# Tensor-engine semaphore bookkeeping: which matmuls and transposes take counts back, and starting credits from the evacuators

A Trainium2 kernel in Tile, reviewed for correctness before it was run.

## The reference

~~~python
import numpy as np
def setup_inputs():
    batch, heads, seq, dim = 8, 8, 512, 64
    return {
        "q": np.random.randn(batch, heads, seq, dim).astype(np.float32),
        "k": np.random.randn(batch, heads, seq, dim).astype(np.float32),
    }
def reference(q: np.ndarray, k: np.ndarray) -> np.ndarray:
    scale = 1.0 / np.sqrt(q.shape[-1])
    return (np.einsum('bhqd,bhkd->bhqk', q, k) * scale).astype(np.float32)
import numpy as _np_drawn
_drawn = setup_inputs
def setup_inputs():
    _np_drawn.random.seed(56809997)
    return _drawn()
~~~

## The kernel before

This version passed the check below.

~~~python
import concourse.bass as bass
import concourse.tile as tile
from concourse import bass_utils, mybir
def kernel_body(
    tc: tile.TileContext,
    q: bass.AP,
    k: bass.AP,
    out: bass.AP,
):
    nc = tc.nc
    B, H, S, D = q.shape
    scale = 1.0 / (D ** 0.5)
    P = 128
    UNITS = B // 2
    N = H
    M = P // (2 * H)
    R = S // M
    J = R // 2
    RO = 8
    U = S // RO
    JP = J // 2
    JJ = J // RO // 2
    W = 8
    IW = W // JJ
    TILES = N // 2
    CHUNKS = 4
    PAIRS = RO
    KEYS = M * 2 * J
    QUERIES = RO * P
    SPARE = N
    f32 = mybir.dt.float32
    bf16 = mybir.dt.bfloat16
    mult = mybir.AluOpType.mult
    names = ["first", "cast", "ready", "moved", "zeroed", "ident", "turn", "pe_act", "pe_dve",
             "act", "dve", "out", "next", "fixed", "second"]
    sem = {name: nc.alloc_semaphore(name) for name in names}
    load_sems = [nc.alloc_semaphore(f"load{n}") for n in range(2 * UNITS)]
    halves = [load_sems[0], nc.alloc_semaphore("load0b")]
    store_sems = [nc.alloc_semaphore(f"store{n}") for n in range(3)]
    ALL = CHUNKS * UNITS
    q_r = q.rearrange("(v b) g (m j) d -> v (b g m) (j d)", b=2, j=R)
    k_r = k.rearrange("(v b) g (m j) d -> v (b g m) (j d)", b=2, j=R)
    out_r = out.rearrange("(v b) (t x h) (u i) k -> (v b t) (h u) x (i k)", b=2, x=2, h=2, i=RO)
    bigs = [nc.alloc_sbuf_tensor(f"big{n}", [P, 2, RO, S], f32)[:] for n in range(3)]
    xb = nc.alloc_sbuf_tensor("xb", [P, 10 * W, 2, D, 2], bf16)[:]
    xs = nc.alloc_sbuf_tensor("xs", [P, 2 * W, 2, D, 2], bf16)[:]
    kq = nc.alloc_sbuf_tensor("kq", [P, 4 + 2 * SPARE, KEYS + QUERIES], bf16)[:]
    identity = nc.alloc_sbuf_tensor("identity", [P, P], f32)[:]
    tp = nc.alloc_psum_tensor("tp", [P, W, P], f32)[:]
    pss = [nc.alloc_psum_tensor(f"ps{n}", [P, 2, S], f32)[:] for n in range(3)]
    def half(h):
        return slice(h * D, (h + 1) * D)
    keys = kq[:, :, :KEYS]
    qz = kq[:, :, KEYS:].rearrange("p n (i c) -> p n i c", i=RO)
    kqw = kq.bitcast(f32)
    kw = kqw[:, :, :KEYS // 2].rearrange("p n (m s j) -> p n m s j", m=M, s=2)
    qw = kqw[:, :, KEYS // 2:].rearrange("p n (i c) -> p n i c", i=RO)
    xbw = xb.bitcast(f32).rearrange("p w s d e -> p w (s d e)")
    xsw = xs.bitcast(f32).rearrange("p w s d e -> p w (s d e)")
    pe = nc.tensor
    def place(v):
        return (0, 4 + SPARE, 4, 4 + SPARE)[v]
    def slot(c):
        return c if c < CHUNKS else c - 2 if c < 3 * CHUNKS else c - 3 * CHUNKS
    def xf(v):
        return bigs[(0, 1, 2, 1)[v]].rearrange("p x i k -> p (x i k)").rearrange(
            "p (x s c) -> p x s c", x=2, s=2)
    def store_buffer(g):
        return bigs[(0, 2, 1)[g % 3]]
    def rows(v, x):
        return (k_r, q_r)[x][v].rearrange("p (s c) -> p s c", s=2)
    def load(v, x):
        nc.sync.dma_start(out=xf(v)[:, x], in_=rows(v, x)).then_inc(load_sems[2 * v + x], 16)
    for s, queue in enumerate((nc.sync, nc.scalar)):
        first_load = queue.dma_start(out=xf(0)[:, 0, s], in_=rows(0, 0)[:, s]
                                     ).then_inc(halves[s], 16)
        tc.no_tile_sem_insts.add(first_load.ins.name)
    tc.close()
    tc.compile()
    for n in range(1, 2 * (UNITS - 1)):
        load(n // 2, n % 2)
    nc.sync.sem_inc(sem["next"], 1)
    for x in range(2):
        nc.sync.wait_ge(sem["cast"], 1 + x)
        load(UNITS - 1, x)
    for g in range(ALL):
        nc.sync.wait_ge(sem["out"], 2 * g + 2)
        nc.sync.dma_start(out=out_r[g], in_=store_buffer(g).rearrange("p x i k -> p x (i k)")
                          ).then_inc(store_sems[g % 3], 16)
        if g < ALL - 1:
            if g < 2:
                nc.sync.wait_ge(sem["cast"], 3 + g)
            else:
                nc.sync.wait_ge(store_sems[(g + 1) % 3], 16 * ((g + 1) // 3))
            if g == 1:
                nc.sync.wait_ge(sem["second"], 1)
            elif g > 1:
                nc.sync.wait_ge(sem["fixed"], g - 1)
            nc.sync.sem_inc(sem["next"], 1)
    for n in range(3):
        nc.sync.wait_ge(store_sems[n], 16 * len(range(n, ALL, 3)))
    nc.gpsimd.memset(identity, 0.0).then_inc(sem["ident"], 1)
    nc.gpsimd.wait_ge(sem["ident"], 1)
    nc.gpsimd.affine_select(out=identity, in_=identity, compare_op=mybir.AluOpType.not_equal,
                            fill=1.0, base=0, pattern=[[-1, P]], channel_multiplier=1
                            ).then_inc(sem["ident"], 1)
    for v in range(UNITS):
        for x in range(2):
            if v or x:
                nc.gpsimd.wait_ge(load_sems[2 * v + x], 16)
            if v == UNITS - 1 and x == 0:
                nc.gpsimd.wait_ge(sem["turn"], CHUNKS)
            w0 = slot(v * CHUNKS + 2 * x) * W
            to = xs if v == 1 and x == 0 else xb[:, w0:w0 + JP]
            for s in range(2):
                if v == x == 0:
                    nc.gpsimd.wait_ge(halves[s], 16)
                src = xf(v)[:, x, s]
                dst = to[:, :, s]
                if x == 0:
                    src = src.rearrange("p (j e d) -> p j e d", e=2, d=D)
                    dst = dst.rearrange("p j d e -> p j e d")
                else:
                    src = src.rearrange("p (j e i d) -> p j e i d", e=2, i=RO, d=D)
                    dst = dst.rearrange("p (i j) d e -> p j e i d", i=RO)
                cast = nc.gpsimd.tensor_copy(out=dst, in_=src)
                if v == 1 and x == 1 and s == 0:
                    cast.then_inc(sem["cast"], 1)
            if v == 0:
                cast.then_inc(sem["first"], 1)
            elif v == 1 and x == 0:
                cast.then_inc(sem["ready"], 2)
            elif x == 1:
                cast.then_inc(sem["cast"], 1)
    def fill(c):
        nc.gpsimd.wait_ge(sem["turn"], c - 1)
        nc.gpsimd.tensor_copy(
            out=xs[:, c % 2 * W:(c % 2 + 1) * W].rearrange("p w s d e -> p (w s d e)"),
            in_=xb[:, slot(c) * W:(slot(c) + 1) * W].rearrange("p w s d e -> p (w s d e)")
        ).then_inc(sem["ready"], 1)
    def fix(copy, g):
        v, t = divmod(g, TILES)
        n = place(v) + 2 * t
        return copy(out=kq[:, g % 2 * 2:g % 2 * 2 + 2].rearrange("p n c -> p (n c)"),
                    in_=kq[:, n:n + 2].rearrange("p n c -> p (n c)"))
    fill(CHUNKS + 2)
    for g in range(3, ALL):
        if g + CHUNKS < ALL:
            fill(g + CHUNKS)
        if g % TILES == 0:
            nc.gpsimd.wait_ge(sem["moved"], 2 * (g // TILES + 1))
        nc.gpsimd.wait_ge(sem["pe_dve"], PAIRS // 2 * (g - 1))
        fix(nc.gpsimd.tensor_copy, g).then_inc(sem["fixed"], 1)
    first = [tp] + [ps.rearrange("p w (c k) -> p (w c) k", k=P) for ps in pss]
    waits = [("next", 1, True), None, None, ("act", 1, False), ("dve", 1, False),
             ("act", 2, False), ("dve", 2, True), ("act", 3, True)]
    def turn(src, dst, take=False):
        for w in range(W):
            if take and w == 0:
                pe.wait_ge(sem["ready"], 1)
            ins = pe.transpose(out=dst[:, w], identity=identity, in_=src[:, w])
            if take and w == 0:
                ins.then_inc(sem["ready"], -1)
        ins.then_inc(sem["turn"], 1)
    def scores(t, p):
        x, i = p // 4, p % 4 * 2
        n = 2 * t + x
        for w in range(2):
            if w == 0 and waits[p]:
                name, count, off = waits[p]
                pe.wait_ge(sem[name], count)
            ins = pe.matmul(out=pss[p % 3][:, w, :], lhsT=qz[:, n, i + w], rhs=keys[:, n],
                            start=True, stop=True)
            if w == 0 and waits[p] and off:
                ins.then_inc(sem[name], -count)
        ins.then_inc(sem["pe_dve" if p % 2 else "pe_act"], 1)
    pe.wait_ge(sem["ident"], 2)
    for c in range(CHUNKS):
        if c % 2 == 0:
            pe.wait_ge(sem["first"], c // 2 + 1)
        turn(xbw[:, c * W:(c + 1) * W], first[c])
    pe.wait_ge(sem["moved"], 2)
    with pe.Fori(0, ALL // 2) as two:
        for t in range(2):
            for p in range(3):
                scores(t, p)
            with pe.If(two < (ALL - CHUNKS) // 2):
                turn(xsw[:, t * W:(t + 1) * W], tp, True)
            for p in range(3, PAIRS):
                scores(t, p)
    def move(copy, c, s, tile_):
        v, t = divmod(c, CHUNKS)
        n0 = place(v)
        h0 = t % 2 * W
        if t < 2:
            src = tile_[half(s)].rearrange("d j (n h m) -> d h n m j", n=N, h=2)
        else:
            src = tile_[half(s)].rearrange("d (i jj) (n h m) -> d h i n m jj", jj=JJ, n=N, h=2)
            h0 = t % 2 * IW
        for h in range(2):
            if t < 2:
                dst = kw[half(h), n0:n0 + N, :, s, h0:h0 + W]
            else:
                dst = qw[half(h), n0:n0 + N, h0:h0 + IW, h * U // 2:(h + 1) * U // 2].rearrange(
                    "d n i (m s jj) -> d s i n m jj", s=2, jj=JJ)[:, s]
            last = copy(out=dst, in_=src[:, h])
        if t == CHUNKS - 1:
            last.then_inc(sem["moved"], 1)
    def evacuator(engine, copy, scaled, parity, done, freed):
        if parity:
            for n in range(2):
                engine.memset(qz[:, n * (2 + SPARE):(n + 1) * (2 + SPARE)], 0.0
                              ).then_inc(sem["zeroed"], 1)
        for c in range(CHUNKS):
            engine.wait_ge(sem["turn"], c + 1)
            if c == 2:
                engine.wait_ge(sem["zeroed"], 2)
            move(copy, c, parity, first[c])
        count = 0
        for g in range(ALL):
            o = store_buffer(g)
            for p in range(parity, PAIRS, 2):
                x, i = p // 4, p % 4 * 2
                count += 1
                engine.wait_ge(done, count)
                ins = scaled(o[:, x, i:i + 2, :], pss[p % 3])
                if p >= PAIRS - 2:
                    ins.then_inc(sem["out"], 1)
                elif p != 5:
                    ins.then_inc(freed, 1)
                c = g + CHUNKS
                if p in (1, 2) and c < ALL:
                    engine.wait_ge(sem["turn"], c + 1)
                    move(copy, c, parity, tp)
            if g == 0 and not parity:
                engine.wait_ge(sem["pe_dve"], PAIRS // 2)
                fix(copy, 2).then_inc(sem["second"], 1)
    evacuator(nc.scalar, nc.scalar.copy,
              lambda o, ps: nc.scalar.mul(out=o, in_=ps, mul=scale),
              0, sem["pe_act"], sem["act"])
    evacuator(nc.vector, nc.vector.tensor_copy,
              lambda o, ps: nc.vector.tensor_scalar(out=o, in0=ps, scalar1=scale, scalar2=None,
                                                    op0=mult),
              1, sem["pe_dve"], sem["dve"])
_INS = ['q', 'k']
_OUTS = [((8, 8, 512, 512), 'float32')]
def kernel(**inputs):
    import numpy as _np
    import concourse.bacc as _bacc
    import concourse.tile as _tile
    from concourse import mybir as _mybir
    from concourse.bass_utils import run_bass_kernel_spmd as _run
    nc = _bacc.Bacc("TRN2", target_bir_lowering=False, num_devices=1)
    arrays, args = {}, []
    for name in _INS:
        a = _np.ascontiguousarray(inputs[name])
        if a.dtype.kind in "iu":
            a = a.astype(_np.int64)
        arrays[f"in_{name}_dram"] = a
        args.append(nc.dram_tensor(f"in_{name}_dram", a.shape, _mybir.dt.from_np(a.dtype), kind="ExternalInput").ap())
    for i, (shape, dtype) in enumerate(_OUTS):
        dt = _mybir.dt.from_np(_np.dtype(dtype))
        args.append(nc.dram_tensor(f"out_{i}_dram", shape, dt, kind="ExternalOutput").ap())
    with _tile.TileContext(nc) as tc:
        kernel_body(tc, *args)
    r = _run(nc, [arrays], core_ids=[0])
    got = tuple(r.results[0][f"out_{i}_dram"] for i in range(len(_OUTS)))
    return got[0]
~~~

## The change

The change separates the points where the tensor engine waits on `act`, `dve` and `ready` from the points where it takes those counts back. The takes for `act` and `dve` move to pairs 1 and 2, whose matmuls carry no wait, and the take for `ready` moves to the second transpose. The first evacuation on each engine grants the counts of one imaginary earlier trip (3 for `act`, 2 for `dve`), so every trip starts by taking back a full set. The same loop body then serves every trip, and the waits for PSUM reuse keep their thresholds.

~~~diff
--- before.py
+++ after.py
@@ -151,29 +151,28 @@
             nc.gpsimd.wait_ge(sem["moved"], 2 * (g // TILES + 1))
         nc.gpsimd.wait_ge(sem["pe_dve"], PAIRS // 2 * (g - 1))
         fix(nc.gpsimd.tensor_copy, g).then_inc(sem["fixed"], 1)
     first = [tp] + [ps.rearrange("p w (c k) -> p (w c) k", k=P) for ps in pss]
-    waits = [("next", 1, True), None, None, ("act", 1, False), ("dve", 1, False),
-             ("act", 2, False), ("dve", 2, True), ("act", 3, True)]
+    waits = [("next", 1), None, None, ("act", 1), ("dve", 1), ("act", 2), ("dve", 2), ("act", 3)]
+    takes = {0: ("next", 1), 1: ("act", 3), 2: ("dve", 2)}
     def turn(src, dst, take=False):
         for w in range(W):
             if take and w == 0:
                 pe.wait_ge(sem["ready"], 1)
             ins = pe.transpose(out=dst[:, w], identity=identity, in_=src[:, w])
-            if take and w == 0:
+            if take and w == 1:
                 ins.then_inc(sem["ready"], -1)
         ins.then_inc(sem["turn"], 1)
     def scores(t, p):
         x, i = p // 4, p % 4 * 2
         n = 2 * t + x
         for w in range(2):
             if w == 0 and waits[p]:
-                name, count, off = waits[p]
-                pe.wait_ge(sem[name], count)
+                pe.wait_ge(sem[waits[p][0]], waits[p][1])
             ins = pe.matmul(out=pss[p % 3][:, w, :], lhsT=qz[:, n, i + w], rhs=keys[:, n],
                             start=True, stop=True)
-            if w == 0 and waits[p] and off:
-                ins.then_inc(sem[name], -count)
+            if w == 0 and p in takes:
+                ins.then_inc(sem[takes[p][0]], -takes[p][1])
         ins.then_inc(sem["pe_dve" if p % 2 else "pe_act"], 1)
     pe.wait_ge(sem["ident"], 2)
     for c in range(CHUNKS):
         if c % 2 == 0:
@@ -205,8 +204,9 @@
                     "d n i (m s jj) -> d s i n m jj", s=2, jj=JJ)[:, s]
             last = copy(out=dst, in_=src[:, h])
         if t == CHUNKS - 1:
             last.then_inc(sem["moved"], 1)
+        return last
     def evacuator(engine, copy, scaled, parity, done, freed):
         if parity:
             for n in range(2):
                 engine.memset(qz[:, n * (2 + SPARE):(n + 1) * (2 + SPARE)], 0.0
@@ -214,9 +214,11 @@
         for c in range(CHUNKS):
             engine.wait_ge(sem["turn"], c + 1)
             if c == 2:
                 engine.wait_ge(sem["zeroed"], 2)
-            move(copy, c, parity, first[c])
+            last = move(copy, c, parity, first[c])
+            if c == 0:
+                last.then_inc(freed, 2 if parity else 3)
         count = 0
         for g in range(ALL):
             o = store_buffer(g)
             for p in range(parity, PAIRS, 2):
~~~

## The check

The check is the build for the chip, then a run in the instruction-level simulator with its race detector on. The run must end, and the outputs must be finite and agree with the reference within bounds. The ways it can end:

A. it passes
B. a data race: two accesses to the same memory (SBUF, PSUM or DRAM) that nothing orders, a PSUM bank conflict among them
C. a semaphore race: a wait that different increments can meet, or an increment or clear that is not ordered with a wait and can change what the wait sees
D. deadlock or hang: instructions wait on each other for ever, whether the build finds the cycle, the simulator stops, or the run times out
E. NaN or inf turns up in an output or on the way
F. wrong values: finite, but they differ from the reference by more than the check allows
G. a read of memory that was never written or still holds another tile's data, or an access out of bounds
H. the build refuses the kernel: no space, an operand or instruction that the hardware rules do not allow, or a check of the builder such as low-precision accumulation
I. the chip stops the program with an error

## The review, before the run

**Counts.** Per trip, ScalarE adds 3 to `act` (p = 0, 2, 4) and VectorE adds 2 to `dve` (p = 1, 3; p = 5 is skipped and p = 7 goes to `out`). The takes are −3 and −2 per trip. The credit `last.then_inc(freed, 2 if parity else 3)` runs once, at c = 0, and `pe.wait_ge(sem["moved"], 2)` orders it before the loop. In later trips, `next` follows `out >= 2g+2`, so `act` = 3 and `dve` = 2 when p = 0 starts. No value goes negative and no wait starves. The sums balance over all 16 trips.

**Ordering of the `act` take.** This is the place to distrust.
- Before the change, −3 landed on p = 7. The next wait on `act` came after `next`. That followed `out` from VectorE's p = 7 evacuation, which waited on `pe_dve` from the second p = 7 matmul. The take had therefore completed before any later wait.
- Now −3 is attached to p = 1, w = 0, and the next wait is p = 3's `("act", 1)` in the same trip. Between them come p = 1 w = 1, the p = 2 pair and, while `two < 6`, a turn. None of these waits for p = 1 to complete.
- The wait on `ready` in the turn is met by gpsimd work from earlier, so it gives no such order. In the last four trips the turn is absent.

The Trainium skill's "PSUM — Partial Sum Buffer" page says that an update attached to an engine instruction fires on its completion, while the sequencer waits only for earlier instructions to be dispatched. The "TensorE: Matmul & The Clock Gate" page gives the engine a 64-deep queue. Program order on the tensor engine therefore does not put the −3 before the p = 3 wait.

In numbers, `act` is 3 when the trip starts. If −3 is still pending, `act >= 1` is already true from last trip's increments. If it has landed, only this trip's p = 0 evacuation can satisfy the wait. Two different increments can meet one wait. In the bad case p = 3 writes `pss[0]` while ScalarE still reads p = 0 from it.

**Ordering of the `dve` take.** −2 sits on p = 2 w = 0 and the next wait is p = 4's `("dve", 1)`. The only wait between them besides the turn's is p = 3's `act >= 1`, which p = 0's evacuation satisfies. That evacuation says nothing about p = 2. The flaw is the same and guards `pss[1]`.

**Timing.** A 512-column matmul takes about 216 ns, so if waits are evaluated at the head of the queue the take will usually have landed about three matmuls later. Values may well come out right in simulation. The missing happens-before edge remains. If the detector accepts same-engine order for takes, the kernel passes.

**Checked and found safe.**
- `ready`: −1 on w = 1 completes before the `turn` increment on w = 7. The next wait on `ready` is a trip later, behind `next`.
- `next`: still taken on p = 0. The following increment comes after `out` for that trip.
- Concurrent increment and take: `fill(6)` could already overlap the c = 5 take of `ready` in the version that passed, so overlap with an increment alone is tolerated. What is new is a take unordered with a later wait.
- `pss` reuse across trips: `out` covers p = 6 and p = 7. VectorE evacuates p = 5 before p = 7, so all three buffers are free at `next`.
- `move` now returns `last`. The `moved` increment is at t = 3 and the credit at c = 0, so no instruction gets two.
- Semaphores left nonzero at the end (`act` = 3, `dve` = 2) are not waited on again.
- Matmul operands, layouts, dtypes, PSUM flags, DMA and numerics are untouched.

**Least trusted line:** `takes = {0: ("next", 1), 1: ("act", 3), 2: ("dve", 2)}`, read against `waits[3]` and `waits[4]`.

Chances: A 0.34, B 0.10, C 0.49, D 0.02, E 0.01, F 0.01, G 0.01, H 0.01, I 0.01.

Forecast: C

## The result

The version failed with a semaphore race.

~~~text
SemaphoreRace: PE (I-316) waits for semaphore $109 act >= 1 but is not ordered after PE (I-298) (decremented it to 0), which can make it false again: on hardware the wait may pass before that, after it, or never.
~~~

## The repair

A later version passed the same check. Against the failing version:

~~~diff
--- before.py
+++ after.py
@@ -32,7 +32,7 @@
     bf16 = mybir.dt.bfloat16
     mult = mybir.AluOpType.mult
     names = ["first", "cast", "ready", "moved", "zeroed", "ident", "turn", "pe_act", "pe_dve",
-             "act", "dve", "out", "next", "fixed", "second"]
+             "act0", "act1", "dve0", "dve1", "out", "next", "fixed", "second"]
     sem = {name: nc.alloc_semaphore(name) for name in names}
     load_sems = [nc.alloc_semaphore(f"load{n}") for n in range(2 * UNITS)]
     halves = [load_sems[0], nc.alloc_semaphore("load0b")]
@@ -153,7 +153,7 @@
         fix(nc.gpsimd.tensor_copy, g).then_inc(sem["fixed"], 1)
     first = [tp] + [ps.rearrange("p w (c k) -> p (w c) k", k=P) for ps in pss]
     waits = [("next", 1), None, None, ("act", 1), ("dve", 1), ("act", 2), ("dve", 2), ("act", 3)]
-    takes = {0: ("next", 1), 1: ("act", 3), 2: ("dve", 2)}
+    takes = [("next", 1), ("act", 3), ("dve", 2)]
     def turn(src, dst, take=False):
         for w in range(W):
             if take and w == 0:
@@ -167,11 +167,13 @@
         n = 2 * t + x
         for w in range(2):
             if w == 0 and waits[p]:
-                pe.wait_ge(sem[waits[p][0]], waits[p][1])
+                name, count = waits[p]
+                pe.wait_ge(sem[f"{name}{t}" if p else name], count)
             ins = pe.matmul(out=pss[p % 3][:, w, :], lhsT=qz[:, n, i + w], rhs=keys[:, n],
                             start=True, stop=True)
-            if w == 0 and p in takes:
-                ins.then_inc(sem[takes[p][0]], -takes[p][1])
+            if w == 0 and p < 3:
+                name, count = takes[p]
+                ins.then_inc(sem[f"{name}{1 - t}" if p else name], -count)
         ins.then_inc(sem["pe_dve" if p % 2 else "pe_act"], 1)
     pe.wait_ge(sem["ident"], 2)
     for c in range(CHUNKS):
@@ -217,7 +219,7 @@
                 engine.wait_ge(sem["zeroed"], 2)
             last = move(copy, c, parity, first[c])
             if c == 0:
-                last.then_inc(freed, 2 if parity else 3)
+                last.then_inc(freed[1], 2 if parity else 3)
         count = 0
         for g in range(ALL):
             o = store_buffer(g)
@@ -229,7 +231,7 @@
                 if p >= PAIRS - 2:
                     ins.then_inc(sem["out"], 1)
                 elif p != 5:
-                    ins.then_inc(freed, 1)
+                    ins.then_inc(freed[g % 2], 1)
                 c = g + CHUNKS
                 if p in (1, 2) and c < ALL:
                     engine.wait_ge(sem["turn"], c + 1)
@@ -239,11 +241,11 @@
                 fix(copy, 2).then_inc(sem["second"], 1)
     evacuator(nc.scalar, nc.scalar.copy,
               lambda o, ps: nc.scalar.mul(out=o, in_=ps, mul=scale),
-              0, sem["pe_act"], sem["act"])
+              0, sem["pe_act"], (sem["act0"], sem["act1"]))
     evacuator(nc.vector, nc.vector.tensor_copy,
               lambda o, ps: nc.vector.tensor_scalar(out=o, in0=ps, scalar1=scale, scalar2=None,
                                                     op0=mult),
-              1, sem["pe_dve"], sem["dve"])
+              1, sem["pe_dve"], (sem["dve0"], sem["dve1"]))
 _INS = ['q', 'k']
 _OUTS = [((8, 8, 512, 512), 'float32')]
 def kernel(**inputs):
~~~

## Which parts matter

Each of these was run through the same check:

- only the part of the repair at lines 156 to 156 (from `takes = {0: ("next", 1), 1: ("act", 3), 2: ("dve", 2)}`) of the failing version: failed with a data race ("PsumBankConflict: PSUM bank conflict (core 0): Activation READ(ps0) and the earlier PE WRITE(ps0) both use PSUM bank 2, partitions 0-31, and nothing orders them: the earlier instruction is PE instruction #53 and engine Activation is only synchronized with PE instructions through #34. Two engines may not access one 2048-byte PSUM bank within the same 32-partition quadrant at the same time, reads included and whether or not their bytes overlap (here partitions 0-127 on PE and 0-127 on Activation): the bank is one single-ported RAM per partition and the har")
- the repair without its part at lines 156 to 156 (from `takes = {0: ("next", 1), 1: ("act", 3), 2: ("dve", 2)}`) of the failing version: passed the check

## Why

**The lines.** `takes = {0: ("next", 1), 1: ("act", 3), 2: ("dve", 2)}`, applied by `if w == 0 and p in takes:`, puts the −3 on `act` on the first matmul of p = 1. The next wait on `act` is `("act", 1)` at p = 3 of the same trip. Those are the only decrement of `act` and the only `act >= 1` wait in the code, so the message's two PE instructions are of these kinds.

**The arithmetic.** `act` holds 3 when a trip starts. In the first trip that is the credit from `last.then_inc(freed, 2 if parity else 3)`. Later it is the previous trip's ScalarE evacuations of p = 0, 2 and 4. The take brings 3 to 0, as in "decremented it to 0". Until it lands, `act >= 1` is already true from the old counts. Once it has landed, only this trip's p = 0 evacuation can meet the wait.

**The missing order.** Between take and wait, the tensor engine's only semaphore wait is on `ready`, in the turn. `fill(c)` raises `ready` after `nc.gpsimd.wait_ge(sem["turn"], c - 1)`, which an earlier turn satisfies, and for the loop's first two turns `cast.then_inc(sem["ready"], 2)` raises it, so it does not depend on that trip's p = 1. Later issue on the same engine is not completion.

In the kernel before, −3 sat on p = 7. The next `act` wait came a trip later, behind `next`, which follows `out` and so p = 7's completion.

**What a stale pass does.** The run with only line 156 replaced shows it. `takes` became a list of tuples while `p in takes` stayed. An integer is never an element of that list, so none of the three takes listed in `takes` ran and the credits satisfied the waits.

If the conflict message counts transposes and matmuls from one:
- the preamble is #1 to #32;
- p = 0 is #33 and #34;
- p = 1 and p = 2 are #35 to #38;
- the turn is #39 to #46;
- p = 3, 4 and 5 are #47 to #52;
- #53 is p = 6, w = 0, which writes `ps0`.

ScalarE, synchronized only through #34, is then reading p = 0 from that same buffer in the first trip. That numbering is an assumption, but it fits #34, #53 and bank 2 (`tp` fills banks 0 and 1).

**The repair.** It splits `act` and `dve` by trip parity. Trip t waits on `sem[f"{name}{t}" if p else name]` and takes from `sem[f"{name}{1 - t}" if p else name]`. Evacuations credit `freed[g % 2]`, and the starting credit goes to `freed[1]`, which trip 0 takes.

The semaphore being taken is therefore neither waited on nor raised in that trip. Its next wait is at p = 3 or p = 4 of the next trip, behind `next` and so behind the take. The waits of a trip start from 0 and count only that trip's evacuations. This cures the fault: stale counts can no longer satisfy the wait.

**What is irrelevant.** Turning `takes` into a list is notation. The repair without it passed. The `ready` take at `w == 1` stays in the repaired version, so it was not the fault.

**Not settled.** The other parts of the repair were run only together. The message names `act` only. `dve`, taken at p = 2 and waited on at p = 4, has the same shape, but splitting `act` alone was not run. Which trip I-298 and I-316 belong to is left open.

## On a chip

It could do harm. The PSUM page of the Trainium skill says an update on an engine instruction fires at completion while the sequencer waits only for dispatch, so the p = 3 wait may pass on old counts and let the matmul write `pss[0]` while ScalarE reads it, which that page describes as a `PSUM_COLLISION` with wrong data. Whether the timing ever brings this about was not run on a chip.

## The review in hindsight

The review forecast C and named the failing pair: the −3 on p = 1, w = 0 against p = 3's `("act", 1)`. The deciding step was to list every wait between the two and ask what each one proves: "None of these waits for p = 1 to complete." It also closed the tempting exit, the turn's `ready` wait, by noting that earlier gpsimd work meets it. The value 3 at trip start then gave "Two different increments can meet one wait."

The predicted damage, p = 3 overwriting `pss[0]` during ScalarE's read of p = 0, is the same kind of conflict on `ps0` that the run with line 156 alone reported.

The 0.34 on A rested on "If the detector accepts same-engine order for takes", which the result rules out. The kernel before did not answer that question, because its takes of `act`, `dve` and `ready` were ordered before the next wait through `next`, and its take of `next` through the waits on `act` and `dve`. There is no real flaw in the argument. The note that `ready` was safe is borne out by the repaired version, which keeps that line.

## What to carry to other kernels

When a decrement moves to another engine instruction, such as a matmul, find the next wait on that semaphore and name the wait or explicit drain between them that proves the decrement has completed; for such an instruction, issue order on one engine does not prove it. Starting credits make this sharper, because a wait can be true from old counts until the take lands. Alternating two semaphores, so that a trip takes from the one it does not wait on, leaves room for a handshake between take and wait, here `next`; check that the handshake does wait for the take to complete. When a container changes from dict to list, check every `in` test on it.
